# A change to a kernel

A Trainium2 kernel in Tile. Each change is traced through the code before it is run; then its result is given, and at the end why.

## The inputs

From the reference program:

~~~python
D_MODEL = 1024
BATCH = 1
SEQ = 2048
DEPTH = 1
EXPAND = 2
D_MIX = EXPAND * D_MODEL
D_CONV = D_MIX // 2
D_LRU = D_MIX - D_CONV
N_CONV_HEADS = 8
N_LRU_HEADS = 16
LRU_HEAD_DIM = D_LRU // N_LRU_HEADS
SHORT_CONV_WIDTH = 3
LRU_CONV_WIDTH = 4
RG_LRU_C = 8.0
RMS_EPS = 1e-6
IN_COLS = 4 * D_CONV + 2 * D_LRU
kernel_name = "hymba_shortconv_rglru_hybrid"
_drawn_inputs = setup_inputs
def setup_inputs(seed: int = 0) -> dict:
    key = jax.random.key(seed)
    ks = jax.random.split(key, 16)
    f32 = jnp.float32
    x = jax.random.normal(ks[0], (BATCH, SEQ, D_MODEL), f32)
    ln_g = 1.0 + 0.02 * jax.random.normal(ks[1], (D_MODEL,), f32)
    w_in = jax.random.normal(ks[2], (D_MODEL, IN_COLS), f32) * D_MODEL ** -0.5
    conv_w = jax.random.normal(ks[3], (SHORT_CONV_WIDTH, D_CONV), f32) * SHORT_CONV_WIDTH ** -0.5
    lru_conv_w = jax.random.normal(ks[4], (LRU_CONV_WIDTH, D_LRU), f32) * LRU_CONV_WIDTH ** -0.5
    lru_conv_b = 0.02 * jax.random.normal(ks[5], (D_LRU,), f32)
    w_a = jax.random.normal(ks[6], (N_LRU_HEADS, LRU_HEAD_DIM, LRU_HEAD_DIM), f32) * LRU_HEAD_DIM ** -0.5
    b_a = 0.02 * jax.random.normal(ks[7], (D_LRU,), f32)
    w_i = jax.random.normal(ks[8], (N_LRU_HEADS, LRU_HEAD_DIM, LRU_HEAD_DIM), f32) * LRU_HEAD_DIM ** -0.5
    b_i = 0.02 * jax.random.normal(ks[9], (D_LRU,), f32)
    a_init = jax.random.uniform(ks[10], (D_LRU,), f32, minval=0.9, maxval=0.999)
    lam = jnp.log(a_init) - jnp.log1p(-a_init)
    conv_out_g = 1.0 + 0.02 * jax.random.normal(ks[11], (D_CONV,), f32)
    lru_out_g = 1.0 + 0.02 * jax.random.normal(ks[12], (D_LRU,), f32)
    w_out = jax.random.normal(ks[13], (D_MIX, D_MODEL), f32) * D_MIX ** -0.5
    final_g = 1.0 + 0.02 * jax.random.normal(ks[14], (D_MODEL,), f32)
    return {"x": x, "ln_g": ln_g, "w_in": w_in, "conv_w": conv_w,
            "lru_conv_w": lru_conv_w, "lru_conv_b": lru_conv_b,
            "w_a": w_a, "b_a": b_a, "w_i": w_i, "b_i": b_i, "lam": lam,
            "conv_out_g": conv_out_g, "lru_out_g": lru_out_g,
            "w_out": w_out, "final_g": final_g}
def setup_inputs(seed=0):
    import zlib
    import numpy as np
    out = dict(_drawn_inputs(seed))
    spreads = {}
    factors = {'ln_g': 2.87,
     'b_a': 8.0,
     'b_i': 8.0,
     'conv_out_g': 32.34,
     'lru_out_g': 32.691,
     'final_g': 8.26,
     'lru_conv_b': 3.058}
    for name, (base, spread) in spreads.items():
        noise = np.random.default_rng([zlib.crc32(name.encode()), seed]).standard_normal(out[name].shape)
        drawn = base * np.exp(spread * noise) if base else spread * noise
        out[name] = __import__('jax').numpy.asarray(drawn.astype(out[name].dtype))
    for name, factor in factors.items():
        out[name] = (out[name] * factor).astype(out[name].dtype)
    return out
~~~

## The kernel

This version passes the check below.

~~~python
from contextlib import ExitStack
import numpy as np
import concourse.bass as bass
import concourse.bacc as bacc
import concourse.tile as tile
from concourse import mybir
from concourse.bass_utils import run_bass_kernel_spmd
from concourse.masks import make_identity
from concourse._compat import with_exitstack
F32 = mybir.dt.float32
F32R = mybir.dt.float32r
AF = mybir.ActivationFunctionType
ALU = mybir.AluOpType
P = 128
D = 1024
S = 2048
C = 512
NC = S // C
NB = C // P
KT = D // P
EPS = 1e-6
PE = mybir.EngineType.PE
R = 64
LN_G, CW, LW, LB, BA, BI, CG, LG = 0, 8, 32, 64, 72, 80, 88, 96
NPAR = 104
GB, GC, GX, GG, GLX, GLG = 0, 8, 16, 24, 32, 40
@with_exitstack
def hymba_kernel(ctx: ExitStack, tc: tile.TileContext, x, xt, w_in, par, lamc, w_gate, w_out, final_g, out):
    nc = tc.nc
    const = ctx.enter_context(tc.tile_pool(name="const", bufs=1))
    tp_ = ctx.enter_context(tc.tile_pool(name="tset", bufs=1))
    sp = ctx.enter_context(tc.tile_pool(name="sset", bufs=7))
    rawp = ctx.enter_context(tc.tile_pool(name="rawp", bufs=10))
    work = ctx.enter_context(tc.tile_pool(name="work", bufs=1))
    small = ctx.enter_context(tc.tile_pool(name="small", bufs=1))
    psu = ctx.enter_context(tc.tile_pool(name="psu", bufs=5, space=bass.MemoryType.PSUM))
    pss = ctx.enter_context(tc.tile_pool(name="pss", bufs=2, space=bass.MemoryType.PSUM))
    psn = ctx.enter_context(tc.tile_pool(name="psn", bufs=1, space=bass.MemoryType.PSUM))
    dram = ctx.enter_context(tc.tile_pool(name="dram", bufs=1, space=bass.MemoryType.DRAM))
    yd = [dram.tile([NB, P, 2 * KT, P], F32, name=f"yd{c}") for c in range(NC)]
    rsd = [dram.tile([NB, 3 * KT, P], F32, name=f"rsd{c}") for c in range(NC)]
    rsx = [dram.tile([NB, P], F32, name=f"rsx{c}") for c in range(2)]
    xnd = [dram.tile([KT, P, C], F32, name=f"xnd{c}") for c in range(2)]
    od = [dram.tile([P, D], F32, name=f"od{b}") for b in range(S // P)]
    def wt(tag, name, n=2 * C, dt=F32, bufs=1):
        return work.tile([P, n], dt, tag=tag, bufs=bufs, name=name)
    IG, O2 = 2, 3
    def piece(name):
        return rawp.tile([P, C], F32, tag="raw", name=name)
    xtags = [("o2", O2), ("o2", O2), ("o2", O2), ("ig", IG), ("ig", IG), ("t", 1), ("u", 1), ("r", 1)]
    x0 = [wt(tag, "x0", bufs=n) for tag, n in xtags]
    for b in range(NB):
        nc.sync.dma_start(x0[b], x[b * P:(b + 1) * P, :])
    pt = const.tile([P, NPAR], F32, name="pt")
    nc.scalar.dma_start(pt, par)
    ident = const.tile([P, P], F32, name="ident")
    make_identity(nc, ident)
    eps = const.tile([P, 1], F32, name="eps")
    nc.vector.memset(eps, EPS)
    warm = const.tile([P, 1], F32, name="warm")
    nc.scalar.activation(out=warm, in_=eps, func=AF.Sqrt)
    sel = const.tile([P, 3 * R], F32R, name="sel")
    nc.gpsimd.memset(sel.bitcast(F32), 0.0)
    nc.gpsimd.memset(sel.bitcast(F32)[:, R:R + 1], 1.0)
    nc.gpsimd.memset(sel.bitcast(F32)[:64, 2 * R:2 * R + 1], 1.0)
    nc.gpsimd.memset(sel.bitcast(F32)[64:, 2 * R + KT:2 * R + KT + 1], 1.0)
    inv_hd = const.tile([R, 1], F32, name="inv_hd")
    nc.vector.memset(inv_hd, 1.0 / 64)
    for i in range(2):
        nc.vector.memset(inv_hd[32 * i:32 * i + KT, :], 1.0 / 128)
    hx = const.tile([P, KT, 4], F32, name="hx")
    hp = const.tile([P, KT, 2], F32, name="hp")
    hl = const.tile([P, KT], F32, name="hl")
    klam = const.tile([P, KT], F32, name="klam")
    nklam = const.tile([P, KT], F32, name="nklam")
    def make_klam():
        lam = small.tile([P, KT], F32, tag="lam", name="lam")
        nc.sync.dma_start(lam, lamc)
        w = [small.tile([P, KT], F32, tag=f"kl{j}", name="kl") for j in range(4)]
        neg, s, s2, acc = w
        nc.vector.tensor_scalar(out=neg, in0=lam, scalar1=-1.0, scalar2=None, op0=ALU.mult)
        nc.vector.tensor_tensor(out=s, in0=lam, in1=neg, op=ALU.min)
        nc.scalar.activation(out=s, in_=s, func=AF.Exp)
        nc.vector.tensor_scalar(out=acc, in0=s, scalar1=2.0, scalar2=None, op0=ALU.add)
        nc.vector.reciprocal(out=acc, in_=acc)
        nc.vector.tensor_tensor(out=s, in0=s, in1=acc, op=ALU.mult)
        nc.vector.tensor_tensor(out=s2, in0=s, in1=s, op=ALU.mult)
        nc.vector.tensor_scalar(out=acc, in0=s2, scalar1=1.0 / 15, scalar2=1.0 / 13,
                                op0=ALU.mult, op1=ALU.add)
        for k in (11, 9, 7, 5, 3):
            nc.vector.tensor_tensor(out=acc, in0=acc, in1=s2, op=ALU.mult)
            nc.vector.tensor_scalar(out=acc, in0=acc, scalar1=1.0 / k, scalar2=None, op0=ALU.add)
        nc.vector.tensor_tensor(out=acc, in0=acc, in1=s2, op=ALU.mult)
        nc.vector.tensor_tensor(out=acc, in0=acc, in1=s, op=ALU.mult)
        nc.vector.tensor_tensor(out=acc, in0=acc, in1=s, op=ALU.add)
        nc.vector.tensor_scalar(out=neg, in0=neg, scalar1=0.0, scalar2=None, op0=ALU.max)
        nc.vector.scalar_tensor_tensor(out=acc, in0=acc, scalar=2.0, in1=neg,
                                       op0=ALU.mult, op1=ALU.add)
        nc.vector.tensor_scalar(out=nklam, in0=acc, scalar1=8.0, scalar2=None, op0=ALU.mult)
        nc.vector.tensor_scalar(out=klam, in0=acc, scalar1=-8.0, scalar2=None, op0=ALU.mult)
    fifo = []
    due = []
    def later(slots, f):
        due.append([slots, f])
    def tick():
        for item in due:
            item[0] -= 1
        now = [item for item in due if item[0] <= 0]
        due[:] = [item for item in due if item[0] > 0]
        for item in now:
            item[1]()
    def pop(n):
        n = max(n, -(-len(fifo) // 8))
        for _ in range(min(n, len(fifo))):
            fifo.pop(0)()
    def tt(out, a, b, op, eng=None):
        (eng or nc.vector).tensor_tensor(out=out, in0=a, in1=b, op=op)
    def split(v, hi, lo, eng):
        nc.scalar.copy(hi, v)
        tt(lo, v, hi.bitcast(F32), ALU.subtract, eng)
    def tmp():
        return small.tile([P, C], F32, tag="st", bufs=2, name="st")
    def s_groups(r, dst):
        a11, a12, a21, a22 = r
        t = {}
        def sp2(i, v, eng=None):
            hi = sp.tile([P, C], F32R, tag="sh", name="sh")
            lo = sp.tile([P, C], F32R, tag="sl", name="sl")
            dst[i] = (hi, lo)
            split(v, hi, lo, eng)
        def g1():
            t[1], t[2] = tmp(), tmp()
            tt(t[1], a21, a22, ALU.add)
            tt(t[2], t[1], a11, ALU.subtract)
            sp2(1, t[2])
        def g3():
            tt(a21, a11, a21, ALU.subtract)
            sp2(3, a21)
        def g5():
            tt(t[2], a12, t[2], ALU.subtract)
            sp2(5, t[2])
        return [lambda: sp2(0, a11, nc.gpsimd), g1, lambda: sp2(2, t[1]), g3,
                lambda: sp2(4, a12, nc.gpsimd), g5, lambda: sp2(6, a22, nc.gpsimd)]
    def t_groups(j, r, dst):
        t = {}
        def sp2(i, v, eng=None):
            hi = tp_.tile([P, C], F32R, tag=f"th{i}{j}", name="th")
            lo = tp_.tile([P, C], F32R, tag=f"tl{i}{j}", name="tl")
            dst[i, j] = (hi, lo)
            split(v, hi, lo, eng)
        def g1():
            b11, b12, b21, b22 = r
            t[1], t[2] = tmp(), tmp()
            tt(t[1], b12, b11, ALU.subtract)
            tt(t[2], b22, t[1], ALU.subtract)
            sp2(1, t[2])
        def g3():
            b11, b12, b21, b22 = r
            tt(b12, b22, b12, ALU.subtract)
            sp2(3, b12)
        def g6():
            b11, b12, b21, b22 = r
            tt(t[2], b21, t[2], ALU.subtract)
            sp2(6, t[2])
        return [lambda: sp2(0, r[0], nc.gpsimd), g1, lambda: sp2(2, t[1]), g3,
                lambda: sp2(4, r[2], nc.gpsimd), lambda: sp2(5, r[3], nc.gpsimd), g6]
    steps = [(kind, h, k) for h in range(2) for k in range(KT) for kind in "lab"]
    steps += [("o", ph, m) for ph in range(2) for m in range(KT)]
    cols = {"l": (GLX, GLG), "a": (GC, GX), "b": (GB, GG)}
    def set_of(n):
        kind, h, _ = steps[n]
        return h + (2 if kind == "o" else 0)
    def load_s(n):
        kind, h, k = steps[n]
        r = [piece("raw") for _ in range(4)]
        if kind != "o":
            for i in range(2):
                for q in range(2):
                    nc.sync.dma_start(r[2 * i + q], w_in[cols[kind][i] + k, q])
            return r
        for i in range(2):
            c, b = divmod(2 * k + i, NB)
            assert c < 2 or normed
            for q in range(2):
                zz, zr = r[2 * i + q].rearrange("p (k t) -> p k t", k=NB), piece("zr")
                k0 = (1 - h) * KT + q * NB
                nc.sync.dma_start(zz, yd[c][b, :, k0:k0 + NB, :])
                zr = zr.rearrange("p (k t) -> p k t", k=NB)
                if h == 1:
                    nc.sync.dma_start(zr, rsd[c][b:b + 1, k0:k0 + NB, :].broadcast_to((P, NB, P)))
                else:
                    nc.sync.dma_start(zr[:64], rsd[c][b:b + 1, k0:k0 + NB, :].broadcast_to((64, NB, P)))
                    k0 += KT
                    nc.sync.dma_start(zr[64:], rsd[c][b:b + 1, k0:k0 + NB, :].broadcast_to((64, NB, P)))
                tt(zz, zz, zr, ALU.mult)
        return r
    def load_t(s, j):
        r = [piece("traw") for _ in range(4)]
        for i in range(2):
            kt = j + i * NB
            for q in range(2):
                if s == 1:
                    src = xnd[q][kt]
                else:
                    k = kt + (3 - s) * KT
                    src = w_out[k * P:(k + 1) * P, q * C:(q + 1) * C]
                nc.sync.dma_start(r[2 * i + q], src)
        return r
    def rstd(rs, ss):
        nc.scalar.activation(out=rs, in_=ss, func=AF.Sqrt, scale=1.0 / D, bias=eps)
        nc.vector.reciprocal(out=rs, in_=rs)
    def norm_rows(b):
        junk = wt(("stA", "stB")[b % 2], "junk")
        ss = small.tile([P, 1], F32, tag="ss", bufs=4, name="ss")
        rs = small.tile([P, 1], F32, tag="rs", bufs=4, name="rs")
        nc.scalar.activation(out=junk, in_=x0[b], func=AF.Square, accum_out=ss)
        rstd(rs, ss)
        nc.vector.tensor_scalar(out=x0[b], in0=x0[b], scalar1=rs, scalar2=0.0,
                                op0=ALU.mult, op1=ALU.add)
    tpn = [0]
    def turn(c, kt, dst, spare=False):
        pool, tag = (psn, "norm") if spare else ((pss, "s"), (psu, "u"))[tpn[0] % 2]
        tp = pool.tile([P, C], F32, tag=tag, name="tp")
        for b in range(NB):
            nc.tensor.transpose(tp[:, b * P:(b + 1) * P], x0[c * NB + b][:, kt * P:(kt + 1) * P], ident)
        g = pt[:, LN_G + kt:LN_G + kt + 1]
        if tpn[0] % 2:
            nc.scalar.activation(out=dst, in_=tp, func=AF.Copy, scale=g)
        else:
            nc.vector.tensor_scalar(out=dst, in0=tp, scalar1=g, scalar2=None, op0=ALU.mult)
        tpn[0] += 1
    def second_sums():
        for c in range(2):
            ss = small.tile([P, NB], F32, tag="ss4", bufs=2, name="ss4")
            rs = small.tile([P, NB], F32, tag="rs4", bufs=2, name="rs4")
            for b in range(NB):
                def one(b=b, c=c, ss=ss):
                    t = wt(("stA", "stB")[b % 2], "xrow")
                    r0 = ((2 + c) * NB + b) * P
                    nc.sync.dma_start(t, x[r0:r0 + P, :])
                    nc.scalar.activation(out=t, in_=t, func=AF.Square, accum_out=ss[:, b:b + 1])
                yield one
            def last(c=c, ss=ss, rs=rs):
                rstd(rs, ss)
                nc.sync.dma_start(rsx[c].rearrange("b p -> p b"), rs)
            yield last
    def second_cols():
        for c in range(2):
            rb = [None]
            for kt in range(KT):
                def one(c=c, kt=kt, rb=rb):
                    if kt == 0:
                        rb[0] = small.tile([P, C], F32, tag="rb", name="rb")
                        nc.sync.dma_start(rb[0].rearrange("p (b q) -> p b q", b=NB),
                                          rsx[c].rearrange("(o b) p -> o b p", o=1).broadcast_to((P, NB, P)))
                    t = piece("xcol")
                    nc.sync.dma_start(t, xt[kt * P:(kt + 1) * P, (2 + c) * C:(3 + c) * C])
                    nc.vector.scalar_tensor_tensor(out=t, in0=t, scalar=pt[:, LN_G + kt:LN_G + kt + 1],
                                                   in1=rb[0], op0=ALU.mult, op1=ALU.mult)
                    nc.sync.dma_start(xnd[c][kt], t)
                yield one
    norm_ps = [None, 0]
    normed = []
    def head_norms(h):
        rs = small.tile([P, C], F32, tag="q1", name="hn")[:R]
        nc.scalar.activation(out=rs, in_=norm_ps[0], func=AF.Sqrt, scale=inv_hd, bias=eps[:R])
        nc.vector.reciprocal(out=rs, in_=rs)
        for i in range(2):
            nc.sync.dma_start(rsd[2 * h + i].rearrange("b h t -> h b t"),
                              rs[32 * i:32 * i + 3 * KT, :].rearrange("h (b t) -> h b t", b=NB))
    def head_sums(h, qh, ql, col, row):
        if norm_ps[1] == 0:
            norm_ps[0] = psn.tile([P, C], F32, tag="norm", name="norm_ps")[:R]
        for i in range(2):
            s0 = col - (32 * i + row)
            for q in (qh, ql):
                nc.tensor.matmul(norm_ps[0], sel[:, s0:s0 + R], q[:, i * C:(i + 1) * C],
                                 start=norm_ps[1] == 0, stop=norm_ps[1] == 8 * KT - 1)
                norm_ps[1] += 1
        if norm_ps[1] == 8 * KT:
            norm_ps[1] = 0
            head_norms(h)
            normed.extend([h] * h)
    def finish(h, kt, y, sil, q, gain, col, row):
        def f1():
            nc.vector.scalar_tensor_tensor(out=sil, in0=y, scalar=gain, in1=sil,
                                           op0=ALU.mult, op1=ALU.mult)
            for i in range(2):
                nc.sync.dma_start(yd[2 * h + i][:, :, kt, :].rearrange("b p t -> p b t"),
                                  sil[:, i * C:(i + 1) * C].rearrange("p (b t) -> p b t", b=NB))
        def f2():
            nc.scalar.activation(out=q, in_=y, func=AF.Square)
        def f3():
            qh, ql = wt("stA", "qh", dt=F32R), wt("stB", "ql", dt=F32R)
            nc.scalar.copy(qh, q)
            tt(ql, q, qh.bitcast(F32), ALU.subtract)
            later(3, lambda: head_sums(h, qh, ql, col, row))
        fifo.extend([f1, f2, f3])
    def silu(g):
        sg = [None]
        def f1():
            sg[0] = wt("ig", "sg", bufs=IG)
            nc.scalar.activation(out=sg[0], in_=g, func=AF.Sigmoid)
        def f2():
            tt(g, g, sg[0], ALU.mult, nc.gpsimd)
        fifo.extend([f1, f2])
    def load_gate_w(k):
        bd = piece("bd")[:, 0:2 * P].rearrange("p (h m) -> p h m", h=2)
        bh = small.tile([P, 2, P], F32R, tag="bh", name="bh")
        bl = small.tile([P, 2, P], F32R, tag="bl", name="bl")
        nc.sync.dma_start(bd, w_gate[k])
        nc.gpsimd.tensor_scalar(out=bh, in0=bd, scalar1=1.0, scalar2=0.0, op0=ALU.mult, op1=ALU.add)
        nc.gpsimd.tensor_tensor(out=bl, in0=bd, in1=bh.bitcast(F32), op=ALU.subtract)
        return bh, bl
    LO, HI = slice(0, 64), slice(64, P)
    N2 = 2 * C
    def lru(h, k):
        o1 = wt("o1", "xl", n=N2 + 4)
        g = wt("o2", "gl", bufs=O2)
        if h == 0:
            nc.gpsimd.memset(o1[:, 0:4], 0.0)
        else:
            nc.scalar.copy(o1[:, 0:4], hx[:, k, :])
        v = {}
        lw = [pt[:, LW + 8 * j + k:LW + 8 * j + k + 1] for j in range(4)]
        def c0():
            v["u"] = wt("u", "u")
            nc.scalar.activation(out=v["u"], in_=o1[:, 1:1 + N2], func=AF.Identity, scale=lw[0],
                                 bias=pt[:, LB + k:LB + k + 1])
        def cj(j):
            nc.vector.scalar_tensor_tensor(out=v["u"], in0=o1[:, 1 + j:1 + j + N2], scalar=lw[j],
                                           in1=v["u"], op0=ALU.mult, op1=ALU.add)
        def keep():
            if h == 0:
                nc.scalar.copy(hx[:, k, :], o1[:, N2:N2 + 4])
        def stack():
            u = v["u"]
            v["gw"] = load_gate_w(k)
            v["st"] = st = [wt("stA", "stA", dt=F32R), wt("stB", "stB", dt=F32R)]
            for j, (hi, lo) in enumerate(((LO, HI), (HI, LO))):
                nc.scalar.copy(st[j][hi], u[hi])
                tt(st[j][lo], u[hi], st[j][hi].bitcast(F32), ALU.subtract)
            later(3, lambda: gates(0))
            later(5, lambda: gates(1))
        def gates(i):
            sl = slice(i * C, (i + 1) * C)
            if i == 0:
                v["r"], v["i"] = wt("r", "r"), wt("ig", "i", bufs=IG)
            ps = []
            for j in range(2):
                ps.append(pss.tile([P, C], F32, tag="s", name="gate"))
                for n in range(2):
                    nc.tensor.matmul(ps[j], v["gw"][n][:, j, :], v["st"][j][:, sl],
                                     start=(n == 0), stop=(n == 1))
            for j, (hi, lo) in enumerate(((LO, HI), (HI, LO))):
                for g_, src, bias in ((v["r"], hi, BA), (v["i"], lo, BI)):
                    nc.scalar.activation(out=g_[hi, sl], in_=ps[j][src], func=AF.Sigmoid,
                                         bias=pt[src, bias + k:bias + k + 1])
            if i == 1:
                fifo.extend([s0, s1, s2, s3, s4, s5, s6])
        def s0():
            tt(v["u"], v["i"], v["u"], ALU.mult)
            v["T"] = wt("ig", "T", bufs=IG)
            nc.scalar.activation(out=v["T"], in_=v["r"], func=AF.Tanh, scale=nklam[:, k:k + 1])
        def s1():
            nc.scalar.activation(out=v["r"], in_=v["r"], func=AF.Exp, scale=klam[:, k:k + 1])
        def s2():
            v["q"] = wt("ig", "q", bufs=IG)
            nc.scalar.activation(out=v["q"], in_=v["r"], func=AF.Square)
        def s3():
            nc.vector.scalar_tensor_tensor(out=v["T"], in0=v["q"], scalar=1.0, in1=v["T"],
                                           op0=ALU.add, op1=ALU.mult)
        def s4():
            nc.scalar.activation(out=v["T"], in_=v["T"], func=AF.Sqrt)
        def s5():
            tt(v["u"], v["T"], v["u"], ALU.mult)
        def s6():
            r = v["r"]
            init = 0.0 if h == 0 else hl[:, k:k + 1]
            nc.vector.tensor_tensor_scan(out=r, data0=r, data1=v["u"], initial=init,
                                         op0=ALU.mult, op1=ALU.add)
            if h == 0:
                nc.vector.tensor_copy(hl[:, k:k + 1], r[:, N2 - 1:N2])
            finish(h, KT + k, r, g, v["u"], pt[:, LG + k:LG + k + 1], 2 * R, KT + k)
        def put(which, bank, other):
            dst = {11: o1[:, 4:4 + C], 12: o1[:, 4 + C:4 + N2], 21: g[:, 0:C], 22: g[:, C:N2]}[which]
            combine(dst, bank, other)
            if which == 12:
                fifo.extend([c0] + [lambda j=j: cj(j) for j in (1, 2, 3)] + [keep, stack])
            if which == 21:
                silu(g)
        return put
    def combine(dst, bank, other):
        if other is None:
            nc.scalar.copy(dst, bank)
        else:
            tt(dst, bank, other, ALU.add)
    tcur = {}
    def conv_a(h, k):
        p = wt("o1", "p", n=N2 + 4)
        xx = wt("o2", "xx", bufs=O2)
        if h == 0:
            nc.gpsimd.memset(p[:, 2:4], 0.0)
        else:
            nc.scalar.copy(p[:, 2:4], hp[:, k, :])
        cw = [pt[:, CW + 8 * j + k:CW + 8 * j + k + 1] for j in range(3)]
        def m0():
            tt(p[:, 4:4 + N2], p[:, 4:4 + N2], xx, ALU.mult)
        def m1():
            tcur["t"] = wt("t", "t")
            nc.scalar.activation(out=tcur["t"], in_=p[:, 2:2 + N2], func=AF.Copy, scale=cw[0])
        def mj(j):
            nc.vector.scalar_tensor_tensor(out=tcur["t"], in0=p[:, 2 + j:2 + j + N2], scalar=cw[j],
                                           in1=tcur["t"], op0=ALU.mult, op1=ALU.add)
        def keep():
            if h == 0:
                nc.scalar.copy(hp[:, k, :], p[:, 2 + N2:4 + N2])
        def put(which, bank, other):
            dst = {11: p[:, 4:4 + C], 12: p[:, 4 + C:4 + N2], 21: xx[:, 0:C], 22: xx[:, C:N2]}[which]
            combine(dst, bank, other)
            if which == 21:
                fifo[0:0] = [m0, m1, lambda: mj(1), lambda: mj(2), keep]
        return put
    def conv_b(h, k):
        t = tcur["t"]
        g = wt("o2", "gb", bufs=O2)
        def put(which, bank, other):
            if which == 11 and other is None:
                tt(t[:, 0:C], bank, t[:, 0:C], ALU.mult)
            elif which == 11 or which == 12:
                b = small.tile([P, C], F32, tag="rr", name="bb")
                combine(b, bank, other)
                sl = slice(0, C) if which == 11 else slice(C, N2)
                tt(t[:, sl], b, t[:, sl], ALU.mult)
            else:
                combine(g[:, 0:C] if which == 21 else g[:, C:N2], bank, other)
            if which == 21:
                silu(g)
                finish(h, k, t, g, t, pt[:, CG + k:CG + k + 1], R, k)
        return put
    fg = [None]
    def outp(ph, m):
        ob = [wt("o2", "ob", bufs=O2) for _ in range(2)]
        xr = [wt("ig", "xr", bufs=IG) for _ in range(2)]
        if ph == 1 and m == 0:
            fg[0] = wt("t", "fg")
            nc.sync.dma_start(fg[0], final_g.rearrange("(o d) -> o d", o=1).broadcast_to((P, D)))
        for i in range(2):
            tb = 2 * m + i
            nc.sync.dma_start(xr[i], x[tb * P:(tb + 1) * P, :] if ph == 0 else od[tb])
        def fin(i):
            tb = 2 * m + i
            if ph == 0:
                tt(xr[i], xr[i], ob[i], ALU.add, nc.gpsimd)
                nc.sync.dma_start(od[tb], xr[i])
                return
            last = m == KT - 1
            tt(ob[i], ob[i], xr[i], ALU.add, None if last else nc.gpsimd)
            ss = small.tile([P, 1], F32, tag="ss", bufs=4, name="ss")
            rs = small.tile([P, 1], F32, tag="rs", bufs=4, name="rs")
            nc.scalar.activation(out=xr[i], in_=ob[i], func=AF.Square, accum_out=ss)
            rstd(rs, ss)
            nc.vector.scalar_tensor_tensor(out=ob[i], in0=ob[i], scalar=rs, in1=fg[0],
                                           op0=ALU.mult, op1=ALU.mult)
            nc.sync.dma_start(out[tb * P:(tb + 1) * P, :], ob[i])
        def put(which, bank, other):
            i, d = which // 10 - 1, which % 10 - 1
            combine(ob[i][:, d * C:(d + 1) * C], bank, other)
            if which == 12:
                fin(0)
            if which == 21:
                fin(1)
        return put
    def mm(bank, S_, T_, i, j, start, stop, more=False):
        sh, sl = S_[i]
        th, tl = T_[i, j]
        js = slice(j * P, (j + 1) * P)
        for n, (a, b) in enumerate(((sh, th), (sh, tl), (sl, th))):
            nc.tensor.matmul(bank, a[:, js], b, start=start and n == 0, stop=stop and n == 2,
                             skip_group_check=more)
    def bank(s=False):
        if s:
            return pss.tile([P, C], F32, tag="s", name="bank")
        return psu.tile([P, C], F32, tag="u", name="bank")
    def sm(tag):
        return small.tile([P, C], F32, tag=tag, name=tag)
    T = {}
    Sn = {}
    raws = {}
    groups = {}
    consumer = {"l": lru, "a": conv_a, "b": conv_b, "o": outp}
    extra = []
    def load_next(n):
        if n < len(steps):
            raws[n] = load_s(n)
            Sn[n] = {}
            groups[n] = s_groups(raws[n], Sn[n])
    def prep(n, i):
        if n < len(steps):
            groups[n][i]()
    with tc.manual_schedule(engines={PE}):
        load_next(0)
        for b in range(NB, 2 * NB):
            nc.sync.dma_start(x0[b], x[b * P:(b + 1) * P, :])
        for b in range(NB):
            norm_rows(b)
        tr = [[None] * 4 for _ in range(NB)]
        Tg = [t_groups(j, tr[j], T) for j in range(NB)]
        for j in range(NB):
            for i in range(2):
                tr[j][2 * i] = piece("traw")
                turn(0, j + i * NB, tr[j][2 * i])
            if j == 0:
                prep(0, 0)
                prep(0, 4)
            Tg[j][0]()
            Tg[j][4]()
        for i in (1, 2, 3, 5, 6):
            prep(0, i)
        for b in range(NB, 2 * NB):
            norm_rows(b)
        make_klam()
        def turn1(j, i):
            tr[j][2 * i + 1] = piece("traw")
            turn(1, j + i * NB, tr[j][2 * i + 1], spare=j > 0)
        for n, (kind, h, k) in enumerate(steps):
            S_ = Sn[n]
            jm = n == 0 or set_of(n) != set_of(n - 1)
            new = n + 1 < len(steps) and set_of(n + 1) != set_of(n)
            put = consumer[kind](h, k)
            if jm:
                bk = {}
                if n == 0:
                    extra += list(second_sums()) + list(second_cols())
                    turn1(0, 0)
                    turn1(0, 1)
                    for i in (0, 4):
                        bk[i] = bank()
                    for j in range(NB):
                        for i in (0, 4):
                            mm(bk[i], S_, T, i, j, j == 0, j == NB - 1)
                    order = (1, 2, 3, 5, 6)
                else:
                    order = range(7)
                for j in range(NB):
                    if n == 0:
                        for i in (1, 2, 3, 5, 6):
                            Tg[j][i]()
                    else:
                        if j == 0:
                            prep(n, 6)
                            Tg[0][6]()
                        else:
                            for i in range(7):
                                Tg[j][i]()
                        if j + 1 < NB:
                            Tg[j + 1] = t_groups(j + 1, load_t(set_of(n), j + 1), T)
                    if j == 2:
                        load_next(n + 1)
                    if j == 3:
                        for i in range(6):
                            prep(n + 1, i)
                    tick()
                    for i in order:
                        if j == 0:
                            bk[i] = bank(s=i in (2, 3))
                        mm(bk[i], S_, T, i, j, j == 0, j == NB - 1)
                        if n == 0 and j + 1 < NB and i in (2, 5):
                            turn1(j + 1, i // 5)
                        if j == NB - 1 and i == order[0]:
                            q1, u2, rr = sm("q1"), sm("u2"), sm("rr")
                            nc.scalar.copy(q1, bk[0])
                    if j < NB - 1:
                        pop(2)
                tt(u2, bk[1], q1, ALU.add)
                tt(rr, bk[2], u2, ALU.add)
                tt(u2, bk[3], u2, ALU.add)
                put(11, bk[4], q1)
                put(22, bk[3], rr)
                put(12, bk[5], rr)
                put(21, bk[6], u2)
                load_next(n + 2)
                continue
            bk = [None] * 4
            for s in range(7):
                if s == 0:
                    prep(n, 6)
                elif n + 1 < len(steps):
                    prep(n + 1, s - 1)
                if new:
                    if s == 0:
                        T2 = {}
                        Tg = [None] * NB
                        Tg[0] = t_groups(0, load_t(set_of(n + 1), 0), T2)
                    else:
                        Tg[0][s - 1]()
                if s == 1 and not (n + 2 < len(steps) and set_of(n + 1) != set_of(n)):
                    load_next(n + 2)
                tick()
                i = s if s < 4 else {4: 0, 5: 2, 6: 3}[s]
                if s < 4:
                    bk[s] = bank()
                for j in range(NB):
                    mm(bk[i], S_, T, s, j, s < 4 and j == 0, j == NB - 1, s > 3)
                if s == 0:
                    q1 = sm("q1")
                    nc.scalar.copy(q1, bk[0])
                elif s == 1:
                    u2 = sm("u2")
                    tt(u2, bk[1], q1, ALU.add)
                elif s == 2:
                    rr = sm("rr")
                    tt(rr, bk[2], u2, ALU.add)
                elif s == 3:
                    put(22, bk[3], rr)
                elif s == 4:
                    put(11, bk[0], None)
                elif s == 5:
                    put(12, bk[2], u2)
                else:
                    put(21, bk[3], u2)
                pop(3)
                if extra and s % 2 and n > 0:
                    extra.pop(0)()
            if new:
                T = T2
        while fifo or due:
            tick()
            pop(8)
_OUT_SHAPE = (1, S, D)
def _columns(a):
    a = np.asarray(a).reshape(-1, KT, P)
    return a.transpose(2, 0, 1).reshape(P, -1)
def kernel(**inputs):
    a = {k: np.ascontiguousarray(v) for k, v in inputs.items()}
    w_in = a["w_in"].reshape(2, KT // 2, P, 6 * KT, P).transpose(3, 0, 2, 1, 4).reshape(6 * KT, 2, P, C)
    wa, wi = a["w_a"], a["w_i"]
    even = (np.arange(2 * KT) % 2 == 0)[:, None, None]
    gate = np.concatenate([np.where(even, wa, wi), np.where(even, wi, wa)], axis=2)
    gate = np.concatenate([gate, gate], axis=1)
    bi = a["b_i"].reshape(KT, 2, 64)[:, ::-1]
    par = np.concatenate([_columns(v) for v in (
        a["ln_g"], a["conv_w"], a["lru_conv_w"], a["lru_conv_b"], a["b_a"], bi,
        a["conv_out_g"], a["lru_out_g"])], axis=1)
    host = {
        "x": a["x"].reshape(S, D),
        "xt": a["x"].reshape(S, D).T,
        "w_in": w_in,
        "par": par,
        "lam": _columns(a["lam"]),
        "w_gate": gate.reshape(KT, 2, P, P).transpose(0, 2, 1, 3),
        "w_out": a["w_out"],
        "final_g": a["final_g"],
    }
    nc = bacc.Bacc("TRN2", target_bir_lowering=False, num_devices=1,
                   dynamic_dma_scratch_size=1024)
    arrays, args = {}, []
    for name, v in host.items():
        v = np.ascontiguousarray(v)
        arrays[f"in_{name}_dram"] = v
        args.append(nc.dram_tensor(f"in_{name}_dram", v.shape, mybir.dt.from_np(v.dtype),
                                   kind="ExternalInput").ap())
    args.append(nc.dram_tensor("out_0_dram", (S, D), F32, kind="ExternalOutput").ap())
    with tile.TileContext(nc) as tc:
        hymba_kernel(tc, *args)
    r = run_bass_kernel_spmd(nc, [arrays], core_ids=[0])
    return r.results[0]["out_0_dram"].reshape(_OUT_SHAPE)
~~~

## The check

Each version is built for the chip and then run in the instruction-level simulator with its race detector on. The run must end, and the outputs must be finite and agree with the reference within bounds. A version can fail by a data race, a semaphore race, a deadlock, NaN or inf, wrong values, a read of memory that it has not written, or a refusal by the build. The simulator fills memory that was never written with NaN and refuses most reads of bytes that still belong to an earlier tile. Tile gives a tile its slot at its first write; tiles of one tag take their slots in the order in which the code first writes them, while other ready work may be reordered; a deadlock over slots is found when the kernel is built.

## Change 1, to the kernel above

~~~diff
--- before.py
+++ after.py
@@ -27,11 +27,11 @@
 @with_exitstack
 def hymba_kernel(ctx: ExitStack, tc: tile.TileContext, x, xt, w_in, par, lamc, w_gate, w_out, final_g, out):
     nc = tc.nc
-    const = ctx.enter_context(tc.tile_pool(name="const", bufs=1))
     tp_ = ctx.enter_context(tc.tile_pool(name="tset", bufs=1))
     sp = ctx.enter_context(tc.tile_pool(name="sset", bufs=7))
-    rawp = ctx.enter_context(tc.tile_pool(name="rawp", bufs=10))
+    rawp = ctx.enter_context(tc.tile_pool(name="rawp", bufs=8))
     work = ctx.enter_context(tc.tile_pool(name="work", bufs=1))
+    const = ctx.enter_context(tc.tile_pool(name="const", bufs=1))
     small = ctx.enter_context(tc.tile_pool(name="small", bufs=1))
     psu = ctx.enter_context(tc.tile_pool(name="psu", bufs=5, space=bass.MemoryType.PSUM))
     pss = ctx.enter_context(tc.tile_pool(name="pss", bufs=2, space=bass.MemoryType.PSUM))
@@ -41,10 +41,11 @@
     rsd = [dram.tile([NB, 3 * KT, P], F32, name=f"rsd{c}") for c in range(NC)]
     rsx = [dram.tile([NB, P], F32, name=f"rsx{c}") for c in range(2)]
     xnd = [dram.tile([KT, P, C], F32, name=f"xnd{c}") for c in range(2)]
+    sd = [dram.tile([7, P, 2, C], F32, name=f"sd{n}") for n in range(3 * KT)]
     od = [dram.tile([P, D], F32, name=f"od{b}") for b in range(S // P)]
     def wt(tag, name, n=2 * C, dt=F32, bufs=1):
         return work.tile([P, n], dt, tag=tag, bufs=bufs, name=name)
-    IG, O2 = 2, 3
+    IG, O2, HL = 2, 3, 4
     def piece(name):
         return rawp.tile([P, C], F32, tag="raw", name=name)
     xtags = [("o2", O2), ("o2", O2), ("o2", O2), ("ig", IG), ("ig", IG), ("t", 1), ("u", 1), ("r", 1)]
@@ -96,7 +97,7 @@
         nc.vector.tensor_scalar(out=neg, in0=neg, scalar1=0.0, scalar2=None, op0=ALU.max)
         nc.vector.scalar_tensor_tensor(out=acc, in0=acc, scalar=2.0, in1=neg,
                                        op0=ALU.mult, op1=ALU.add)
-        nc.vector.tensor_scalar(out=nklam, in0=acc, scalar1=8.0, scalar2=None, op0=ALU.mult)
+        nc.vector.tensor_scalar(out=nklam, in0=acc, scalar1=4.0, scalar2=None, op0=ALU.mult)
         nc.vector.tensor_scalar(out=klam, in0=acc, scalar1=-8.0, scalar2=None, op0=ALU.mult)
     fifo = []
     due = []
@@ -120,14 +121,18 @@
         tt(lo, v, hi.bitcast(F32), ALU.subtract, eng)
     def tmp():
         return small.tile([P, C], F32, tag="st", bufs=2, name="st")
-    def s_groups(r, dst):
+    def s_tile(dst, i):
+        t = sp.tile([P, 2, C], F32R, tag="s", name="s")
+        dst[i] = (t[:, 0, :], t[:, 1, :])
+        return t
+    def s_groups(n, r, dst):
         a11, a12, a21, a22 = r
         t = {}
         def sp2(i, v, eng=None):
-            hi = sp.tile([P, C], F32R, tag="sh", name="sh")
-            lo = sp.tile([P, C], F32R, tag="sl", name="sl")
-            dst[i] = (hi, lo)
-            split(v, hi, lo, eng)
+            tile_ = s_tile(dst, i)
+            split(v, tile_[:, 0, :], tile_[:, 1, :], eng)
+            if n < 3 * KT:
+                nc.sync.dma_start(sd[n][i], tile_.bitcast(F32))
         def g1():
             t[1], t[2] = tmp(), tmp()
             tt(t[1], a21, a22, ALU.add)
@@ -141,6 +146,11 @@
             sp2(5, t[2])
         return [lambda: sp2(0, a11, nc.gpsimd), g1, lambda: sp2(2, t[1]), g3,
                 lambda: sp2(4, a12, nc.gpsimd), g5, lambda: sp2(6, a22, nc.gpsimd)]
+    def s_loads(n, dst):
+        def one(i):
+            tile_ = s_tile(dst, i)
+            nc.sync.dma_start(tile_.bitcast(F32), sd[n - 3 * KT][i])
+        return [lambda i=i: one(i) for i in range(7)]
     def t_groups(j, r, dst):
         t = {}
         def sp2(i, v, eng=None):
@@ -210,7 +220,7 @@
         nc.scalar.activation(out=rs, in_=ss, func=AF.Sqrt, scale=1.0 / D, bias=eps)
         nc.vector.reciprocal(out=rs, in_=rs)
     def norm_rows(b):
-        junk = wt(("stA", "stB")[b % 2], "junk")
+        junk = wt("o1", "junk", n=2 * C + 4)[:, 0:D]
         ss = small.tile([P, 1], F32, tag="ss", bufs=4, name="ss")
         rs = small.tile([P, 1], F32, tag="rs", bufs=4, name="rs")
         nc.scalar.activation(out=junk, in_=x0[b], func=AF.Square, accum_out=ss)
@@ -235,7 +245,7 @@
             rs = small.tile([P, NB], F32, tag="rs4", bufs=2, name="rs4")
             for b in range(NB):
                 def one(b=b, c=c, ss=ss):
-                    t = wt(("stA", "stB")[b % 2], "xrow")
+                    t = wt("hl", "xrow", bufs=HL)
                     r0 = ((2 + c) * NB + b) * P
                     nc.sync.dma_start(t, x[r0:r0 + P, :])
                     nc.scalar.activation(out=t, in_=t, func=AF.Square, accum_out=ss[:, b:b + 1])
@@ -249,8 +259,8 @@
             rb = [None]
             for kt in range(KT):
                 def one(c=c, kt=kt, rb=rb):
-                    if kt == 0:
-                        rb[0] = small.tile([P, C], F32, tag="rb", name="rb")
+                    if True:
+                        rb[0] = piece("rb")
                         nc.sync.dma_start(rb[0].rearrange("p (b q) -> p b q", b=NB),
                                           rsx[c].rearrange("(o b) p -> o b p", o=1).broadcast_to((P, NB, P)))
                     t = piece("xcol")
@@ -262,7 +272,7 @@
     norm_ps = [None, 0]
     normed = []
     def head_norms(h):
-        rs = small.tile([P, C], F32, tag="q1", name="hn")[:R]
+        rs = piece("hn")[:R]
         nc.scalar.activation(out=rs, in_=norm_ps[0], func=AF.Sqrt, scale=inv_hd, bias=eps[:R])
         nc.vector.reciprocal(out=rs, in_=rs)
         for i in range(2):
@@ -291,10 +301,10 @@
         def f2():
             nc.scalar.activation(out=q, in_=y, func=AF.Square)
         def f3():
-            qh, ql = wt("stA", "qh", dt=F32R), wt("stB", "ql", dt=F32R)
+            qh, ql = wt("hl", "qh", dt=F32R, bufs=HL), wt("hl", "ql", dt=F32R, bufs=HL)
             nc.scalar.copy(qh, q)
             tt(ql, q, qh.bitcast(F32), ALU.subtract)
-            later(3, lambda: head_sums(h, qh, ql, col, row))
+            later(7, lambda: head_sums(h, qh, ql, col, row))
         fifo.extend([f1, f2, f3])
     def silu(g):
         sg = [None]
@@ -336,12 +346,12 @@
         def stack():
             u = v["u"]
             v["gw"] = load_gate_w(k)
-            v["st"] = st = [wt("stA", "stA", dt=F32R), wt("stB", "stB", dt=F32R)]
+            v["st"] = st = [wt("hl", "st", dt=F32R, bufs=HL) for _ in range(2)]
             for j, (hi, lo) in enumerate(((LO, HI), (HI, LO))):
                 nc.scalar.copy(st[j][hi], u[hi])
                 tt(st[j][lo], u[hi], st[j][hi].bitcast(F32), ALU.subtract)
-            later(3, lambda: gates(0))
-            later(5, lambda: gates(1))
+            later(8, lambda: gates(0))
+            later(9, lambda: gates(1))
         def gates(i):
             sl = slice(i * C, (i + 1) * C)
             if i == 0:
@@ -357,7 +367,7 @@
                     nc.scalar.activation(out=g_[hi, sl], in_=ps[j][src], func=AF.Sigmoid,
                                          bias=pt[src, bias + k:bias + k + 1])
             if i == 1:
-                fifo.extend([s0, s1, s2, s3, s4, s5, s6])
+                fifo.extend([s0, s1, s2, s3, s4, s6])
         def s0():
             tt(v["u"], v["i"], v["u"], ALU.mult)
             v["T"] = wt("ig", "T", bufs=IG)
@@ -365,14 +375,11 @@
         def s1():
             nc.scalar.activation(out=v["r"], in_=v["r"], func=AF.Exp, scale=klam[:, k:k + 1])
         def s2():
-            v["q"] = wt("ig", "q", bufs=IG)
-            nc.scalar.activation(out=v["q"], in_=v["r"], func=AF.Square)
+            nc.scalar.activation(out=v["T"], in_=v["T"], func=AF.Sqrt)
         def s3():
-            nc.vector.scalar_tensor_tensor(out=v["T"], in0=v["q"], scalar=1.0, in1=v["T"],
+            nc.vector.scalar_tensor_tensor(out=v["u"], in0=v["r"], scalar=1.0, in1=v["u"],
                                            op0=ALU.add, op1=ALU.mult)
         def s4():
-            nc.scalar.activation(out=v["T"], in_=v["T"], func=AF.Sqrt)
-        def s5():
             tt(v["u"], v["T"], v["u"], ALU.mult)
         def s6():
             r = v["r"]
@@ -381,7 +388,7 @@
                                          op0=ALU.mult, op1=ALU.add)
             if h == 0:
                 nc.vector.tensor_copy(hl[:, k:k + 1], r[:, N2 - 1:N2])
-            finish(h, KT + k, r, g, v["u"], pt[:, LG + k:LG + k + 1], 2 * R, KT + k)
+            finish(h, KT + k, r, g, r, pt[:, LG + k:LG + k + 1], 2 * R, KT + k)
         def put(which, bank, other):
             dst = {11: o1[:, 4:4 + C], 12: o1[:, 4 + C:4 + N2], 21: g[:, 0:C], 22: g[:, C:N2]}[which]
             combine(dst, bank, other)
@@ -422,16 +429,17 @@
                 fifo[0:0] = [m0, m1, lambda: mj(1), lambda: mj(2), keep]
         return put
     def conv_b(h, k):
-        t = tcur["t"]
         g = wt("o2", "gb", bufs=O2)
         def put(which, bank, other):
-            if which == 11 and other is None:
-                tt(t[:, 0:C], bank, t[:, 0:C], ALU.mult)
-            elif which == 11 or which == 12:
-                b = small.tile([P, C], F32, tag="rr", name="bb")
-                combine(b, bank, other)
-                sl = slice(0, C) if which == 11 else slice(C, N2)
-                tt(t[:, sl], b, t[:, sl], ALU.mult)
+            t = tcur["t"]
+            if which == 11:
+                tt(other, bank, other, ALU.add)
+                tt(t[:, 0:C], other, t[:, 0:C], ALU.mult)
+            elif which == 12 and other is None:
+                tt(t[:, C:N2], bank, t[:, C:N2], ALU.mult)
+            elif which == 12:
+                tt(other, bank, other, ALU.add)
+                tt(t[:, C:N2], other, t[:, C:N2], ALU.mult)
             else:
                 combine(g[:, 0:C] if which == 21 else g[:, C:N2], bank, other)
             if which == 21:
@@ -486,15 +494,16 @@
         return small.tile([P, C], F32, tag=tag, name=tag)
     T = {}
     Sn = {}
-    raws = {}
     groups = {}
     consumer = {"l": lru, "a": conv_a, "b": conv_b, "o": outp}
     extra = []
     def load_next(n):
         if n < len(steps):
-            raws[n] = load_s(n)
             Sn[n] = {}
-            groups[n] = s_groups(raws[n], Sn[n])
+            if set_of(n) == 1:
+                groups[n] = s_loads(n, Sn[n])
+            else:
+                groups[n] = s_groups(n, load_s(n), Sn[n])
     def prep(n, i):
         if n < len(steps):
             groups[n][i]()
@@ -507,8 +516,9 @@
         tr = [[None] * 4 for _ in range(NB)]
         Tg = [t_groups(j, tr[j], T) for j in range(NB)]
         for j in range(NB):
+            both = wt("hl", "traw", bufs=HL)
             for i in range(2):
-                tr[j][2 * i] = piece("traw")
+                tr[j][2 * i] = both[:, i * C:(i + 1) * C]
                 turn(0, j + i * NB, tr[j][2 * i])
             if j == 0:
                 prep(0, 0)
@@ -523,13 +533,17 @@
         def turn1(j, i):
             tr[j][2 * i + 1] = piece("traw")
             turn(1, j + i * NB, tr[j][2 * i + 1], spare=j > 0)
+        ORDER = (0, 1, 3, 2, 4, 5, 6)
+        pend = None
         for n, (kind, h, k) in enumerate(steps):
             S_ = Sn[n]
             jm = n == 0 or set_of(n) != set_of(n - 1)
-            new = n + 1 < len(steps) and set_of(n + 1) != set_of(n)
+            last = n + 1 == len(steps)
+            new = not last and set_of(n + 1) != set_of(n)
             put = consumer[kind](h, k)
             if jm:
                 bk = {}
+                order = ORDER
                 if n == 0:
                     extra += list(second_sums()) + list(second_cols())
                     turn1(0, 0)
@@ -539,26 +553,24 @@
                     for j in range(NB):
                         for i in (0, 4):
                             mm(bk[i], S_, T, i, j, j == 0, j == NB - 1)
-                    order = (1, 2, 3, 5, 6)
-                else:
-                    order = range(7)
+                    order = (1, 3, 2, 5, 6)
                 for j in range(NB):
                     if n == 0:
-                        for i in (1, 2, 3, 5, 6):
+                        for i in order:
                             Tg[j][i]()
                     else:
                         if j == 0:
                             prep(n, 6)
                             Tg[0][6]()
                         else:
-                            for i in range(7):
+                            for i in order:
                                 Tg[j][i]()
                         if j + 1 < NB:
                             Tg[j + 1] = t_groups(j + 1, load_t(set_of(n), j + 1), T)
                     if j == 2:
                         load_next(n + 1)
                     if j == 3:
-                        for i in range(6):
+                        for i in ORDER[:6]:
                             prep(n + 1, i)
                     tick()
                     for i in order:
@@ -581,49 +593,62 @@
                 put(21, bk[6], u2)
                 load_next(n + 2)
                 continue
-            bk = [None] * 4
-            for s in range(7):
+            bk = {}
+            for s in range(8 if new or last else 7):
+                i = (0, 6, 1, 3, 2, 4, 5, 6)[s]
                 if s == 0:
                     prep(n, 6)
-                elif n + 1 < len(steps):
-                    prep(n + 1, s - 1)
+                elif not last and s < 7:
+                    prep(n + 1, ORDER[s - 1])
                 if new:
                     if s == 0:
                         T2 = {}
                         Tg = [None] * NB
                         Tg[0] = t_groups(0, load_t(set_of(n + 1), 0), T2)
-                    else:
-                        Tg[0][s - 1]()
-                if s == 1 and not (n + 2 < len(steps) and set_of(n + 1) != set_of(n)):
+                    elif s == 1:
+                        Tg[0][0]()
+                    elif s > 2:
+                        Tg[0][ORDER[s - 2]]()
+                if s == 1 and not new:
                     load_next(n + 2)
                 tick()
-                i = s if s < 4 else {4: 0, 5: 2, 6: 3}[s]
-                if s < 4:
-                    bk[s] = bank()
-                for j in range(NB):
-                    mm(bk[i], S_, T, s, j, s < 4 and j == 0, j == NB - 1, s > 3)
-                if s == 0:
-                    q1 = sm("q1")
-                    nc.scalar.copy(q1, bk[0])
-                elif s == 1:
-                    u2 = sm("u2")
-                    tt(u2, bk[1], q1, ALU.add)
-                elif s == 2:
-                    rr = sm("rr")
-                    tt(rr, bk[2], u2, ALU.add)
-                elif s == 3:
-                    put(22, bk[3], rr)
-                elif s == 4:
-                    put(11, bk[0], None)
-                elif s == 5:
-                    put(12, bk[2], u2)
+                if s == 1:
+                    if pend is not None:
+                        S6, B, put0, u20 = pend
+                        for j in range(NB):
+                            mm(B, S6, T, 6, j, False, j == NB - 1, True)
+                        put0(21, B, u20)
+                        pend = None
                 else:
-                    put(21, bk[3], u2)
+                    b = {0: "A", 1: "A", 2: "A", 5: "A", 3: "B", 6: "B", 4: "C"}[i]
+                    first = b not in bk
+                    if first:
+                        bk[b] = bank()
+                    for j in range(NB):
+                        mm(bk[b], S_, T, i, j, first and j == 0, j == NB - 1, not first)
+                    if i == 0:
+                        q1 = sm("q1")
+                        nc.scalar.copy(q1, bk["A"])
+                    elif i == 1:
+                        u2 = sm("u2")
+                        nc.scalar.copy(u2, bk["A"])
+                    elif i == 2:
+                        rr = sm("rr")
+                        nc.scalar.copy(rr, bk["A"])
+                        put(22, bk["B"], rr)
+                    elif i == 4:
+                        put(11, bk["C"], q1)
+                    elif i == 5:
+                        put(12, bk["A"], None)
+                    elif i == 6:
+                        put(21, bk["B"], u2)
                 pop(3)
                 if extra and s % 2 and n > 0:
                     extra.pop(0)()
             if new:
                 T = T2
+            elif not last:
+                pend = (S_, bk["B"], put, u2)
         while fifo or due:
             tick()
             pop(8)
~~~

### Trace

1. The hunks, in order.
- Pools: `const` moves after `work`; `rawp` goes from 10 to 8 slots.
- New DRAM tiles `sd` [7,P,2,C] for 24 steps; `HL = 4`.
- `nklam` factor 8 becomes 4.
- `s_groups`: tags `sh`/`sl` become one tag `s` [P,2,C], 7 slots, also stored to `sd`; `s_loads` reads them back.
- `norm_rows` junk goes to tag `o1`; `xrow`, `qh`/`ql`, `st` and the first `traw` pairs go to tag `hl`; `rb` and `hn` become pieces.
- `later` counts become 7, 8 and 9. The LRU chain loses `q` and one step, and finishes with `q = r`.
- `conv_b` reads `tcur["t"]` inside `put` and works in place on `other`.
- `load_next` picks loads for set 1. Prep order becomes `ORDER`.
- Normal steps use three banks A, B, C, and product 6 is deferred to the next step (`pend`).

2. Are the bank sums right? With U2 = P0+P1, the outputs are c11 = P0+P4, c22 = U2+P2+P3, c12 = U2+P2+P5 and c21 = U2+P3+P6. New order: A=P0 (copied to q1), A+=P1 (u2), B=P3, A+=P2 (rr) and `put(22, bk["B"], rr)`, C=P4 with q1, A+=P5 alone, B+=P6 with u2. All four match. `first and j == 0` starts each bank once, and no other start enters that bank while its tile lives. Partial reads of A and B sit between accumulations, which the Trainium skill's PSUM page allows when synchronised.

3. Does anything needed by `pend` get recycled? u2 has one slot; the pending `put0(21, B, u20)` is at s=1 and the next u2 write at s=2. T is unchanged because a `new` step finishes product 6 itself at s=7. jm steps never meet a `pend`. In written order a normal step has at most A, B, C live = 3 of 5 `u` slots, since the previous B has its last read at s=1.

4. S slots, 7. At s=0 `prep(n, 6)` finds (n-1,6) and (n,0)..(n,5) live. It waits for matmul (n,0) at that same s=0, and is itself used only at the next step's s=1 or this step's s=7. Then (n+1,0) takes the slot freed by the s=1 pending matmul. At s=2, 3, 4, 5, 6 the preps 1, 3, 2, 4, 5 take the slots that products 1, 3, 2, 4, 5 free. No PE matmul precedes its own release. At step 0, j=3, six preps wait for step 0's last products, with PE free to run them. Closed.

5. T tiles on a `new` step: `Tg[0][0]()` at s=1 follows product 0; s=3..7 write groups 1, 3, 2, 4, 5 after products 1, 3, 2, 4, 5 at s=2..6; group 6 comes in the next step. Group 2 reads t[1] made by group 1; g3 changes only b12, which group 2 does not read. Closed.

6. `conv_b` reads t. conv_a's put(21) now runs at the conv_b step's s=1 and puts m0..keep at the fifo front; s=1 pops m0, m1, mj(1); s=2 pops mj(2), keep. `put(11)` is at s=5. At s=5 t is complete. q1 is overwritten in place after its last use. Each tensor_tensor has at most one PSUM input.

7. Tag `hl`, 4 slots. Step 0: four `both` tiles, all released by step 0's Tg[3] group 6. Steady state: stack at 46 s=0; gates at 47 s=1 and s=2; LRU f3 at 47 s=5; conv f3 at 45 s=2, its sums at 46 s=2. Live peaks are LRU q + conv q = 4, then conv q + st = 4. `xrow` in steps 1 to 4 can be a fifth, for example at 3 s=3. It waits for sums at 3 s=5, and no PE operation before that needs a later `hl` tile. Around step 24: conv q allocated at 24 j=0 is summed at 25 s=3; LRU q is summed at 25 s=0; st comes at 25 s=1. Still 4.

8. Could gates fire in a jm step, where bk[2] and bk[3] hold both `s` banks until the puts? That would deadlock PE. LRU step 21: stack at 22 s=0, eight ticks give 23 s=1 and nine give s=2. Step 45 gives 47 likewise. Step 24's stack at 25 s=1 gives 26 s=2 and s=3. None lands in 24, 48 or 56.

9. Tag `raw`, 8 slots. Normal, outside set 1: raw(n+1) and raw(n+2) fill eight; `bd`, `rb`, `xcol` and `hn` wait for a11's release through prep(n+1,3) at s=3, which needs only earlier matmuls. Out steps: zr3 is a ninth and waits the same way; its user is the next step's prep. Step 48, j=2: traw3 four plus raw(49) four plus zr3; traw3 is freed by Tg[3], which needs no raw slot. Closed.

10. `assert c < 2 or normed`: step 52 is loaded at 50 s=1. Step 47's put(21) at s=7, f3 at 48 j=0, seven ticks reach 49 s=3; head_norms(1) has run. The count stays 16 calls × 4 = 64 per half. head_norms(0) comes at 25 s=3, before step 48's loads.

11. `sd`: every prep with n<24, item 6 included, stores before step n+24 loads; w_in does not depend on h, so the data are the same. The F32R tile is filled through `bitcast(F32)`, as `sel` is, with already rounded values. `xnd`: 26 extras at three per step from step 1 end in step 9, before step 23's load_t. All traced before their reads.

12. LRU mathematics: L = 8·softplus·r, a = exp(-L), tanh(L/2) = (1-a)/(1+a). (1+a)·sqrt(tanh(L/2)) = sqrt(1-a²). The order s0..s4 multiplies u by i, (r+1), T while r still holds a. After the scan, f1 reads r before f2 squares it in place; `hl[:, k]` is copied earlier in code. The tag `r` is next written 21 ticks later. Correct.

13. Single-slot and small tags. `o1`: junk tiles end before xl. `o2`: old ob[1] frees at s=1, new obs start at s=4. `ig`: the new xr[1] waits for the previous fin(1), which needs only earlier PE work. `t`: the previous one is freed at s=2 of the LRU step. Closed.

14. Space in bytes per partition, padded to 32: tset 114688; sset 28672; rawp 16384; work 12288+8192+12288+16384+4128 = 53280; small 160+384+4096+6144+2048 = 12832; const 2080. The sum is 227936. 224 KiB is 229376; less a 1024-byte scratch, 228352 remain. It fits by 416 bytes, if nothing else of size is reserved; the printed lines show nothing else.

15. Weighing: no fault found. The riskiest new access is the deferred product 6, whose S tile, bank B and u2 outlive their step; it closes by `if s == 1:` preceding the u2 write at s=2 and by (n,6) taking the slot of product 0. The remaining doubt is the 416-byte margin. The forecast is a pass.

Verdict before the run: it passes the check (chance of passing: 84 in 100).

### Result

The version passed the check.

## Why change 1 passed

A near version deadlocked:

~~~text
DeadlockException: Deadlock detected!
Tile p_711 (needed by I-713, InstMemset from kernel.py::410) is waiting for a slot of tag 'o1' of pool 'work' (bufs=1); all of that tag's slots are held by xl_396.
Tile traw_403 (needed by I-409, InstTensorScalarPtr from kernel.py::240) is waiting for a slot of tag 'raw' of pool 'rawp' (bufs=8); all of that tag's slots are held by traw_215, traw_222, traw_245, traw_252, traw_267, traw_274, traw_289, traw_296.
If the tiles on a line above must be live at the same time, raise bufs= for their tag or give some of them another tag.
  line 688, in kernel: with tile.TileContext(nc) as tc:
~~~

From that version to this one:

~~~diff
--- before.py
+++ after.py
@@ -221,5 +221,5 @@
         nc.vector.reciprocal(out=rs, in_=rs)
     def norm_rows(b):
-        junk = wt("hl", "junk", bufs=HL)
+        junk = wt("o1", "junk", n=2 * C + 4)[:, 0:D]
         ss = small.tile([P, 1], F32, tag="ss", bufs=4, name="ss")
         rs = small.tile([P, 1], F32, tag="rs", bufs=4, name="rs")
@@ -517,6 +517,7 @@
         Tg = [t_groups(j, tr[j], T) for j in range(NB)]
         for j in range(NB):
+            both = wt("hl", "traw", bufs=HL)
             for i in range(2):
-                tr[j][2 * i] = piece("traw")
+                tr[j][2 * i] = both[:, i * C:(i + 1) * C]
                 turn(0, j + i * NB, tr[j][2 * i])
             if j == 0:
~~~

The easiest place to break is the start-up of step 0. The change cuts `rawp` from 10 slots to 8. Before any product, the j loop turns two column tiles for each of four j. Each is still needed by later groups of `t_groups`: `b11` by g1, `b21` by g6.

In the near version these eight were `piece("traw")` and filled all eight slots, which the message lists. `turn1(0, 0)` then needs a ninth, traw_403, written by the `tensor_scalar` in `turn`. None of the eight can be freed first: g1 of j=0 reads `b12`, which is traw_403 itself. That is the cycle. The p_711 line is likely its consequence: step 0 cannot finish, so xl_396 keeps the single `o1` slot.

`both = wt("hl", "traw", bufs=HL)` moves the eight halves into four `hl` tiles, leaving `raw` for the `turn1` pieces. The kernel before the change was protected by 10 slots: eight plus the two of `turn1(0, …)`.

The `junk` move belongs with it. The second `norm_rows` loop follows the four `both` tiles, so a junk in `hl` would wait for slots that only `turn1` data can free, while `turn1` needs those normalised rows (not run). `o1` is still free then. The rule, that a tile waits for a slot of its tag, comes from the message.

On a chip. No chip run of this version is shown, and a pass in the simulator leaves that open.

The trace in hindsight. The forecast was right, but the trace only partly closed the deciding risk. Step 7 notes "four `both` tiles" for step 0, and step 13 that the junk tiles end before xl. Step 9, on tag `raw`, counts normal steps, out steps and step 48 but not step 0, where the near version stopped.

Three numbers are false. Step 12's "next written 21 ticks later" does not hold around the jm steps. Gates(0) of step 21 is at 23 s=1 and of step 24 at 26 s=2: 6 + 4 + 7 + 3 = 20 ticks. Step 0 to step 3 is 20 as well. Step 4's "six preps wait for step 0's last products" should be four: products 0 and 4 of step 0 are issued for every j before the j loop, so two S slots are free by then. Step 7's "`xrow` in steps 1 to 4" should be steps 1 to 3: at three extras per step the eighth and last `xrow` is at 3 s=5, and the first extra of step 4 is the `last` of `second_sums`. Step 9 also lists `bd` among the pieces that wait in normal steps, but a normal LRU step's stack comes at s=0 of the next step, before `load_next(n + 2)` at s=1 fills the tag; step 1, where the stack is at s=1, is the exception. No harm follows.

Step 14's sum, 227936, recounts correctly; that it fits beside whatever else is reserved is settled for this build by the pass.

To carry over. When a change cuts a tag's slot count, count the tiles of that tag live during start-up too, and check that the tag's slots are never all held by tiles that must stay until a further tile of the same tag has been written. Where tiles move to another tag, check the temporaries that share it.
